# A change to a kernel

A Trainium2 kernel in raw Bass. Each change is traced through the code before it is run; then its result is given, and at the end why.

## The inputs

From the reference program:

~~~python
D_MODEL = 2048
BATCH = 1
SEQ = 256
DEPTH = 2
DEC_BATCH = 8
DEC_SEQ = 8
PAST_LEN = 2048
PAGE_SIZE = 128
N_MIXERS = 2
N_DELTA_LAYERS = (DEPTH + 1) // N_MIXERS
N_POOL_LAYERS = DEPTH // N_MIXERS
EXPAND = 2
D_INNER = EXPAND * D_MODEL
HEAD_DIM = 128
N_QK_HEADS = D_MODEL // HEAD_DIM
N_V_HEADS = D_INNER // HEAD_DIM
QK_DIM = N_QK_HEADS * HEAD_DIM
CONV_WIDTH = 4
CONV_DIM = 2 * QK_DIM + D_INNER
DELTA_IN_DIM = CONV_DIM + D_INNER + 2 * N_V_HEADS
CHUNK = 64
POOL_WINDOWS = (2, 4, 8, 16)
N_POOL_GROUPS = len(POOL_WINDOWS)
POOL_GROUP_DIM = D_INNER // N_POOL_GROUPS
POOL_BUF = max(POOL_WINDOWS) - 1
NORM_EPS = 1e-6
kernel_name = 'hybrid_gated_delta_pool_decoder_step'
_drawn_inputs = setup_inputs
def setup_inputs(seed: int = 0) -> dict:
    key = jax.random.key(seed)
    ks = jax.random.split(key, 20)
    f32 = jnp.float32
    nd, npl = N_DELTA_LAYERS, N_POOL_LAYERS
    dt = jnp.exp(jax.random.uniform(ks[7], (nd, N_V_HEADS), f32, np.log(1e-3), np.log(1e-1)))
    return {
        'x_prompt': jax.random.normal(ks[0], (BATCH, SEQ, D_MODEL), f32),
        'x_sample': jax.random.normal(ks[1], (DEC_BATCH, DEC_SEQ, D_MODEL), f32),
        'state_delta': 0.1 * jax.random.normal(ks[2], (nd, DEC_BATCH, N_V_HEADS, HEAD_DIM, HEAD_DIM), f32),
        'cache_conv': jax.random.normal(ks[3], (nd, DEC_BATCH, CONV_WIDTH - 1, CONV_DIM), f32),
        'cache_pool': jax.random.normal(ks[4], (npl, DEC_BATCH, POOL_BUF, D_INNER), f32),
        'norm_w': 1.0 + 0.02 * jax.random.normal(ks[5], (DEPTH, D_MODEL), f32),
        'final_norm_w': 1.0 + 0.02 * jax.random.normal(ks[6], (D_MODEL,), f32),
        'delta_w_in': jax.random.normal(ks[8], (nd, D_MODEL, DELTA_IN_DIM), f32) * D_MODEL ** -0.5,
        'delta_conv_w': jax.random.normal(ks[9], (nd, CONV_WIDTH, CONV_DIM), f32) * CONV_WIDTH ** -0.5,
        'delta_a_log': jnp.log(jax.random.uniform(ks[10], (nd, N_V_HEADS), f32, 1.0, 16.0)),
        'delta_dt_bias': dt + jnp.log(-jnp.expm1(-dt)),
        'delta_o_norm_w': 1.0 + 0.02 * jax.random.normal(ks[11], (nd, HEAD_DIM), f32),
        'delta_w_out': jax.random.normal(ks[12], (nd, D_INNER, D_MODEL), f32) * D_INNER ** -0.5,
        'pool_w_in': jax.random.normal(ks[13], (npl, D_MODEL, 2 * D_INNER), f32) * D_MODEL ** -0.5,
        'pool_w_group': jax.random.normal(ks[14], (npl, N_POOL_GROUPS, POOL_GROUP_DIM, POOL_GROUP_DIM), f32) * POOL_GROUP_DIM ** -0.5,
        'pool_scale': 1.0 + 0.02 * jax.random.normal(ks[15], (npl, D_INNER), f32),
        'pool_w_out': jax.random.normal(ks[16], (npl, D_INNER, D_MODEL), f32) * D_INNER ** -0.5,
    }
def setup_inputs(seed=0):
    import zlib
    import numpy as np
    out = dict(_drawn_inputs(seed))
    spreads = {}
    factors = {'final_norm_w': 2.789, 'delta_o_norm_w': 4.822, 'pool_scale': 6.801}
    for name, (base, spread) in spreads.items():
        noise = np.random.default_rng([zlib.crc32(name.encode()), seed]).standard_normal(out[name].shape)
        drawn = base * np.exp(spread * noise) if base else spread * noise
        out[name] = __import__('jax').numpy.asarray(drawn.astype(out[name].dtype))
    for name, factor in factors.items():
        out[name] = (out[name] * factor).astype(out[name].dtype)
    return out
~~~

## The kernel

This version passes the check below. Parts that the changes do not touch are left out, as marked.

~~~python
import concourse.bass as bass
from concourse import mybir
P = 128
NPT, NSEQ, SLEN = 256, 8, 8
T = NPT + NSEQ * SLEN
DM, DI = 2048, 4096
KT = DM // P
NH = DM // P
QKV = 2 * DM + DI
TAPS = 4
SW = SLEN + TAPS - 1
S_AT = NPT + TAPS - 1
# ... lines 13 to 23 left out
S_LEVELS = 3
PK = 4
LEAD = 2
# ... lines 27 to 29 left out
HEADS = 4
# ... lines 31 to 38 left out
def build(nc, x_prompt, x_sample, state_delta, cache_conv, cache_pool, norm_w, final_norm_w, delta_w_in,
          delta_conv_w, delta_a_log, delta_dt_bias, delta_o_norm_w, delta_w_out, pool_w_in, pool_w_group,
          pool_scale, pool_w_out, y_prompt, y_sample, new_sd_p, new_cc_p, new_cp_p, new_sd_s, new_cc_s, new_cp_s):
    def place(at, name, shape, dt=F32):
        size = 1 if dt == U8 else 4
        for n in shape:
            size *= n
        t = nc.alloc_sbuf_tensor_at(name, [P] + list(shape), dt, offset=at[0])
        at[0] += (size + 31) // 32 * 32
        return t
    m = [(nc.sbuf_base + 31) // 32 * 32]
    xhi = place(m, "xhi", [KT, T], F32R)
    xlo = place(m, "xlo", [KT, T], F32R)
    wraw = place(m, "wraw", [4, PK * 256])
    whi = place(m, "whi", [4, PK * 256], F32R)
    wlo = place(m, "wlo", [4, PK * 256], F32R)
    branch = place(m, "branch", [2 * KT, T])
    ident = place(m, "ident", [P])
# ... lines 57 to 82 left out
    lmat = place(a, "lmat", [5, P])
    xm = place(a, "xm", [5, P])
    ym = place(a, "ym", [5, P])
    p1 = place(a, "p1", [5, P])
# ... lines 87 to 108 left out
    tri_p = place(g, "tri_p", [P])
    tri_s = place(g, "tri_s", [P])
    blk_s = place(g, "blk_s", [P])
# ... lines 112 to 117 stand in the diff
    ge = place(g, "ge", [3, 32])
    gg = place(g, "gg", [3, 32])
    gcs = place(g, "gcs", [3, 32])
# ... lines 121 to 142 left out
    ps = nc.alloc_psum_tensor("ps", [P, 8, 512], F32)
    D0, D1, D2, D3 = (ps[:, n, :] for n in (4, 5, 6, 7))
# ... lines 145 to 147 left out
    def E(name):
        if name not in sems:
            sems[name] = nc.alloc_semaphore(name)
        return sems[name]
    w_in = delta_w_in[0].rearrange("(k p) c -> p k c", p=P)
# ... lines 153 to 159 left out
    def blocks(v, n):
        return v.rearrange("p (u c) -> p u c", u=n)
# ... lines 162 to 172 left out
    def load(sp, n, slot, halves):
# ... lines 174 to 176 left out
        for dst, src in halves:
            sp.dma_start(dst, src).then_inc(E(f"w_landed{slot}"), 16)
    def one_block(slot, w3, k0, c1):
        dst = wraw[:, slot, :].rearrange("p (k c) -> p k c", k=PK)
        return ((dst[:, 0:2, :], w3[:, k0:k0 + 2, bass.ds(c1, 256)]),
                (dst[:, 2:4, :], w3[:, k0 + 2:k0 + 4, bass.ds(c1, 256)]))
    def split_hi(act, n, slot, width=1024):
        act.wait_ge(E(f"w_landed{slot}"), (n - slot) * 8 + 32)
        if not (isinstance(n, int) and n < 4):
            act.wait_ge(E("w_used"), n - 3)
        nc.scalar.activation(whi[:, slot, 0:width], wraw[:, slot, 0:width], ACT.Copy).then_inc(E("w_hi"), 1)
    def split_lo(dve, n, slot, width=1024):
        dve.wait_ge(E("w_hi"), n + 1)
        nc.vector.tensor_tensor(wlo[:, slot, 0:width], wraw[:, slot, 0:width], whi[:, slot, 0:width].bitcast(F32),
                                ALU.subtract).then_inc(E("w_lo"), 1)
    def k_tile(slot, k_w, hi, lo, k_x, pair, first, last):
        mm = nc.tensor.matmul
        for h in range(2):
            w = slice(256 * k_w + P * h, 256 * k_w + P * h + P)
            o = ps[:, 2 * pair + h, 0:T]
            mm(o, whi[:, slot, w], hi[:, k_x, :], start=first, stop=False)
            mm(o, whi[:, slot, w], lo[:, k_x, :], start=False, stop=False)
            done = mm(o, wlo[:, slot, w], hi[:, k_x, :], start=False, stop=last)
        return done
    sq_tok = convout[:].rearrange("p n c -> p (n c)")[:, 0:768].rearrange("p (m c) -> p m c", m=2)
    with nc.Block() as block:
        @block.sync
        def _(sp):
            def two_blocks(slot, k0, c1, c2):
                dst = wraw[:, slot, :].rearrange("p (k c) -> p k c", k=PK)
                return ((dst[:, :, 0:P], w_in[:, k0:k0 + PK, bass.ds(c1, P)]),
                        (dst[:, :, P:2 * P], w_in[:, k0:k0 + PK, bass.ds(c2, P)]))
# ... lines 209 to 211 left out
            for src, r, n in ((norm_w.rearrange("n (k c) -> (n k) c", c=P), 0, 32),
                              (final_norm_w.rearrange("(k c) -> k c", c=P), 32, 16),
                              (pool_scale[0].rearrange("(k c) -> k c", c=P), 48, 32), (delta_o_norm_w, 80, 1)):
                sp.dma_start(vrow[r:r + n, :], src).then_inc(E("rows_in"), 16)
            for h in range(2):
                sp.dma_start(crow[:, h, :], delta_conv_w[0, 2 * h:2 * h + 2, :].rearrange(
                    "j (n c) -> (j n) c", c=P)).then_inc(E("rows_in"), 16)
# ... lines 219 to 226 stand in the diff
                for n0, n1, c0 in ((0, 1, i * P), (1, 2, i * P + DM), (2, 4, i * 256 + 2 * DM)):
                    sp.dma_start(cc_in[0:24, n0:n1, :].rearrange("p n c -> p (n c)"), cc[:, bass.ds(c0, (n1 - n0) * P)]
                                 ).then_inc(E("cc_landed"), 16)
            def head_piece(i, n, j):
                load(sp, n + j, j % 4, two_blocks(j, PK * j, i * P, i * P + DM) if j < 4 else
                     one_block(j % 4, w_in, PK * (j % 4), i * 256 + (2 * DM if j < 8 else QKV)))
# ... lines 233 to 250 left out
            def cache_store(i):
                sp.wait_ge(E("cc_out"), i + 1)
                s_rows, p_rows = new_cc_s[0].rearrange("b r c -> (b r) c"), new_cc_p[0, 0]
                for n0, n1, c0 in ((0, 1, i * P), (1, 2, i * P + DM), (2, 4, i * 256 + 2 * DM)):
                    v = cc_out[:, n0:n1, :].rearrange("p n c -> p (n c)")
                    sp.dma_start(s_rows[:, bass.ds(c0, (n1 - n0) * P)], v[0:24, :]).then_inc(E("cc_dma"), 16)
                    sp.dma_start(p_rows[:, bass.ds(c0, (n1 - n0) * P)], v[24:27, :]).then_inc(E("cc_dma"), 16)
# ... lines 258 to 305 left out
        def _(pool):
            gp = nc.gpsimd
            for t in (ident, mask_p, tri_p, blk_s):
                gp.memset(t[:], 0.0 if t in (ident, mask_p) else 1.0).then_inc(E("consts"), 1)
            gp.memset(ones[:], 1.0).then_inc(E("consts"), 1)
            gp.memset(minushalf[:], -0.5).then_inc(E("consts"), 1)
            gp.memset(lv[:], 1.0).then_inc(E("consts"), 1)
            gp.memset(seqmask[:], 1.0).then_inc(E("consts"), 1)
# ... lines 314 to 318 left out
            keep_where(ident[:], ident[:], 0, [[-1, P]], 1, 1.0, ALU.not_equal).then_inc(E("ident"), 1)
# ... lines 320 to 326 left out
            pool.wait_ge(E("ident"), 1)
            for h in range(2):
                gp.tensor_copy(shift[:, 64 * h:64 * h + 64], ident[:, 64:P]).then_inc(E("consts"), 1)
            pool.wait_ge(E("consts"), 16)
            for step, (base, pattern, cm) in enumerate(((0, [[-SLEN, NSEQ]], 1), (SLEN - 1, [[SLEN, NSEQ]], -1))):
# ... lines 332 to 344 left out
            gp.tensor_copy(level[:], lv[:]).then_inc(E("c_all"), 1)
            pool.wait_ge(E("x_lo"), KT)
            pool.wait_ge(E("ht_saved"), 16)
            gp.memset(convin[:, :, 0:TAPS - 1], 0.0).then_inc(E("conv_zero"), 1)
            for e in ("pe", "act", "dve"):
                pool.wait_ge(E(f"{e}_round"), 1)
            gp.memset(ud_s[:], 0.0)
            gp.memset(small[:], 0.0).then_inc(E("pool_round"), 1)
            def delta(n):
                rounds(pool, n)
                pool.wait_ge(E("ident"), 1)
                for u in range(5):
                    last = gp.tensor_tensor(xm[:, u, :], ident[:], ones[:], ALU.mult)
                last.then_inc(E("x_init"), 1)
                pool.wait_ge(E("sum_sb"), n)
                gp.tensor_tensor(small[:, 8:14], small[:, 0:6], minushalf[:, 0:6], ALU.pow).then_inc(E("rnorm"), 1)
                pool.wait_ge(E("rnorm"), n)
                pool.wait_ge(E("cur"), n)
                gp.tensor_tensor(small[:, 16:20].rearrange("p (v c) -> p v c", v=2),
                                 small[:, 8:10].rearrange("p (o c) -> p o c", o=1).to_broadcast([P, 2, 2]),
                                 cur[:, EGC:EGC + 4].rearrange("p (v c) -> p v c", v=2), ALU.mult)
                gp.tensor_tensor(small[:, 20:21], small[:, 10:11], cur[:, EGC + 4:EGC + 5], ALU.mult).then_inc(E("rqe"), 1)
                pool.wait_ge(E("dec"), n)
                pool.wait_ge(E("qk_r"), n)
                for v in range(2):
                    gp.tensor_tensor(amat[:, 2 * v:2 * v + 2, :], qk_r[:, 0:2, :], dec[:, 2 * v:2 * v + 2, :], ALU.mult)
                gp.tensor_tensor(amat[:, 4, :], qk_r[:, 2, :], dec[:, 4, :], ALU.mult).then_inc(E("a_mat"), 1)
                pool.wait_ge(E("k_tok"), n)
                gp.tensor_tensor(k_m[:], k_tok[:, 2:3, :].to_broadcast([P, NSEQ, P]), wide(seqmask[:], NSEQ), ALU.mult
# ... lines 374 to 376 left out
                gp.tensor_tensor(sv, sv, wide(cur[:, EGL + 4:EGL + 20], 16), ALU.mult).then_inc(E("s_scaled"), 1)
                pool.wait_ge(E("osum_sb"), n)
                gp.tensor_tensor(small[:, 32:37], small[:, 24:29], minushalf[:, 0:5], ALU.pow).then_inc(E("ro"), 1)
                pool.wait_ge(E("ro"), n)
                gp.tensor_tensor(small[:, 40:41], ones[:, 0:1], ones[:, 0:1], ALU.mult).then_inc(E("pool_round"), 1)
# ... lines 382 to 385 left out
        def _(act):
            sc = nc.scalar
            for k in range(0, KT, 2):
                act.wait_ge(E("tiles_t"), k + 1)
                sc.activation(ht[:, k, :], ps[:, 4 + k % 4, 0:T], ACT.Copy).then_inc(E("even_tiles"), 1)
# ... lines 391 to 393 left out
                sc.activation(sq[:, k % 4, :], ht[:, k, :], ACT.Square).then_inc(E("sq_even"), 1)
            act.wait_ge(E("odd_tiles"), KT // 2)
            act.dma_start(ht_dram, ht[:].rearrange("p k t -> p (k t)")).then_inc(E("ht_saved"), 16)
# ... lines 397 to 403 stand in the diff
            split_hi(act, HEADS, 0)
            split_hi(act, HEADS + 1, 1)
            act.wait_ge(E("gvec_in"), 32)
            sc.activation(gvec[:, 0, :], gvec[:, 0, :], ACT.Exp).then_inc(E("g_act"), 1)
            act.wait_ge(E("graw"), 1)
            sc.activation(gt[:], graw[:, :, 0:32], ACT.Tanh, scale=0.5).then_inc(E("g_act"), 1)
# ... lines 410 to 413 left out
            act.wait_ge(E("g_act"), 4)
            sc.activation(ge[:], ge[:], ACT.Ln, bias=1.0).then_inc(E("g_act"), 1)
            split_hi(act, HEADS + 2, 2)
# ... lines 417 to 427 stand in the diff
                return not isinstance(i, int)
            def qk_evac(i, used):
# ... lines 430 to 432 left out
                sc.activation(convin[:, 0:2, TAPS - 1:S_AT], ps[:, 0:2, 0:NPT], ACT.Copy)
                sc.activation(conv_strips(convin, 0, 2, TAPS - 1, SLEN), toks(ps[:, 0:2, NPT:T]), ACT.Copy
                              ).then_inc(E("qk_evac"), 1)
            def v_evac(i, used):
# ... lines 437 to 439 left out
                sc.activation(convin[:, 2:4, TAPS - 1:S_AT], ps[:, 2:4, 0:NPT], ACT.Copy)
                sc.activation(conv_strips(convin, 2, 4, TAPS - 1, SLEN), toks(ps[:, 2:4, NPT:T]), ACT.Copy
                              ).then_inc(E("v_evac"), 1)
            def z_evac(i, used):
# ... lines 444 to 446 left out
                sc.activation(zraw[:], ps[:, 0:2, 0:T], ACT.Copy).then_inc(E("z_evac"), 1)
            def cc_evac(i):
# ... lines 449 to 451 left out
                sc.activation(conv_strips(convin, 0, 4, 0, TAPS - 1),
                              D0[:, 384:480].rearrange("p (n b r) -> p n b r", n=4, b=NSEQ), ACT.Copy
                              ).then_inc(E("cc_evac"), 1)
            def cc_tail(i):
# ... lines 456 to 459 left out
                sc.activation(tail[:, :, 0:24].rearrange("p n (b r) -> p n b r", b=NSEQ),
                              conv_strips(convin, 0, 4, SLEN, TAPS - 1), ACT.Copy)
                sc.activation(tail[:, :, 24:27], convin[:, :, NPT:NPT + 3], ACT.Copy).then_inc(E("tail"), 1)
            def cc_store(i):
                if loop_of(i):
# ... lines 465 to 470 stand in the diff
                    last = sc.activation(dst[:, 4, :], D1[:, 0:P], ACT.Copy)
                last.then_inc(E(name), 1)
# ... lines 473 to 475 left out
            def delta(n, split, cached, next_decays):
# ... lines 477 to 483 left out
                for q in range(2):
                    sc.activation(samp[:, q, :].rearrange("p (o b s) -> p o b s", o=2, b=NSEQ),
                                  sample_cols(q, q + 1).to_broadcast([P, 2, NSEQ, SLEN]), ACT.Copy)
                sc.activation(samp[:, 2, :].rearrange("p (o b s) -> p o b s", o=2, b=NSEQ), sample_cols(2, 4), ACT.Copy
# ... lines 488 to 490 left out
                for q, bank in ((1, D1), (0, D0)):
# ... lines 492 to 500 left out
                sc.activation(k_t[:], blocks(D3[:, 0:384], 3), ACT.Copy)
                sc.activation(kq_in[:, 0, :], D3[:, 256:320], ACT.Copy)
                sc.activation(kq_in[:, 1, :], samp[:, 0, 0:64], ACT.Copy).then_inc(E("k_t"), 1)
                split(3)
                act.wait_ge(E("xt"), (n - 1) * LEVELS + 1)
                copy_units(ym, "y", True)
                act.wait_ge(E("at_ps"), n)
                sc.activation(a_t[:, 0:4, :], blocks(D2, 4), ACT.Copy)
# ... lines 509 to 515 stand in the diff
                    copy_units(ym, "y", k < S_LEVELS)
                    if k == 2:
                        act.wait_ge(E("ksqs_ps"), n)
                        sc.activation(ksqs[:], blocks(D3[:, 0:256], 2), ACT.Copy).then_inc(E("ksqs"), 1)
                act.wait_ge(E("u0_ps"), n)
                sc.activation(u_m[:], blocks(D1[:, 0:384], 3), ACT.Copy).then_inc(E("u0"), 1)
# ... lines 522 to 526 left out
                sc.activation(s_p[:], blocks(D0[:, 0:256], 2), ACT.Copy).then_inc(E("s0"), 1)
                split(9)
                act.wait_ge(E("u1_ps"), n)
                sc.activation(u_m[:, 0:2, :], blocks(D2[:, 0:256], 2), ACT.Copy).then_inc(E("u1"), 1)
# ... lines 531 to 533 left out
                for u in range(5):
                    sc.activation(p1[:, u, :], o_m[:, u, :], ACT.Square, accum_out=small[:, 48 + u:49 + u]
# ... lines 536 to 538 left out
                sc.activation(small[:, 60:61], ones[:, 0:1], ACT.Copy).then_inc(E("act_round"), 1)
            act.wait_ge(E("x_lo"), KT)
            act.wait_ge(E("ht_saved"), 16)
# ... lines 542 to 548 stand in the diff
            cc_store(0)
            for j in range(10, 12 + LEAD):
                split_hi(act, HEADS + j, j % 4)
            z_evac(0, HEADS + 12)
            act.wait_ge(E("t_exp"), 1)
            decays(1)
            sc.activation(small[:, 61:62], ones[:, 0:1], ACT.Copy).then_inc(E("act_round"), 1)
            with act.Fori(1, NH) as i:
                def split(j, i=i):
                    split_hi(act, i * 12 + (HEADS + LEAD + j), (LEAD + j) % 4)
                    if j == 3:
                        qk_evac(i, i * 12 + (HEADS + 4))
                    if j == 8:
                        v_evac(i, i * 12 + (HEADS + 8))
# ... lines 563 to 566 left out
                z_evac(i, i * 12 + (HEADS + 12))
            delta(NH, lambda j: None, lambda: None, lambda: None)
        @block.vector
        def _(dve):
            v = nc.vector
            for k in range(1, KT, 2):
                dve.wait_ge(E("tiles_t"), k + 1)
                v.tensor_copy(ht[:, k, :], ps[:, 4 + k % 4, 0:T]).then_inc(E("odd_tiles"), 1)
# ... lines 575 to 580 left out
            v.tensor_scalar(vecs[:, V_SCALE:V_O + 1], ps[:, 1, V_SCALE:V_O + 1], 0.5, None, ALU.mult).then_inc(E("vecs"), 1)
            cw = ps[:, 2, 0:256].rearrange("p (t n) -> p t n", t=TAPS)
# ... lines 583 to 589 left out
            v.tensor_scalar(rb[:], ps[:, 0, 0:T], 1.0 / DM, EPS, ALU.mult, ALU.add).then_inc(E("ms"), 1)
# ... lines 591 to 594 left out
            def low_x(k):
                dve.wait_ge(E("x_hi"), k + 1)
                v.tensor_tensor(xlo[:, k, :], sq[:, k % 4, :], xhi[:, k, :].bitcast(F32), ALU.subtract
                                ).then_inc(E("x_lo"), 1)
            for k in range(KT):
                if k >= 4:
                    dve.wait_ge(E("x_lo"), k - 3)
                v.scalar_tensor_tensor(sq[:, k % 4, :], ht[:, k, :], vecs[:, k:k + 1], rb[:], ALU.mult, ALU.mult
# ... lines 603 to 618 stand in the diff
            v.tensor_tensor(gy[:], graw[:, :, 32:64], gvec[:, 1:2, :].to_broadcast([P, 3, 32]), ALU.add).then_inc(E("gy"), 1)
            split_lo(dve, HEADS + 2, 2)
            split_lo(dve, HEADS + 3, 3)
            dve.wait_ge(E("g_act"), 2)
            def put(col0, src):
                v.tensor_copy(table[:, :, col0:col0 + 4].rearrange("p h (v c) -> p h v c", v=2),
                              src[:, 0:2, :].rearrange("p c (h v) -> p h v c", v=2))
                for q in range(2):
                    last = v.tensor_copy(table[64 * q:64 * q + 64, :, col0 + 4],
                                         src[64 * q:64 * q + 64, 2, :].rearrange("p (h v) -> p h v", v=2)[:, :, q])
# ... lines 629 to 639 left out
            split_lo(dve, HEADS + 4, 0)
            split_lo(dve, HEADS + 5, 1)
            v.tensor_scalar(gy[:], gt[:], -0.5, -0.5, ALU.mult, ALU.add)
            v.tensor_scalar(ge[:], gt[:], 0.25, 0.25, ALU.mult, ALU.add).then_inc(E("g_vec"), 1)
# ... lines 644 to 650 stand in the diff
            v.tensor_tensor(gt[:], gl3, gcs[:], ALU.subtract).then_inc(E("g_vec"), 1)
            put(GC, gcs)
            v.tensor_copy(table[:, :, EGL:EGL + 4].rearrange("p h (c v) -> p h c v", v=2),
                          gl3[:, 0:2, :].rearrange("p c (h v) -> p h c v", v=2))
            v.tensor_copy(table[:, :, EGL + 4:EGL + 20].rearrange("p h (b v) -> p h b v", v=2),
                          D3[:, 0:256].rearrange("p (b h v) -> p h b v", b=NSEQ, v=2))
            dve.wait_ge(E("g_vec"), 5)
# ... lines 658 to 665 stand in the diff
            def conv_weights(i):
                v.tensor_copy(cwcur[:], convw[:, bass.ds(i, 1), :, :].rearrange("p h q t -> p (h q) t"))
                v.tensor_copy(gc_next[:], table[:, bass.ds(i, 1), GC:GC + 5].rearrange("p h c -> p (h c)")
# ... lines 669 to 690 left out
            def delta(n, d, split, conv_next, weights_next, decays_next):
# ... lines 692 to 708 left out
                v.tensor_scalar(vb[:, 4, :], D1[:, 384:512], cur[:, HBETA + 4:HBETA + 5], None, ALU.mult).then_inc(E("vb"), 1)
                dve.wait_ge(E("rnorm"), n)
                v.tensor_tensor(k_tok[:], blocks(D1[:, 0:384], 3), wide(small[:, 11:14], 3), ALU.mult).then_inc(E("k_tok"), 1)
# ... lines 712 to 721 left out
                v.tensor_tensor(qk_r[:], blocks(D1[:, 0:384], 3), wide(small[:, 8:11], 3), ALU.mult).then_inc(E("qk_r"), 1)
# ... lines 723 to 725 left out
                v.copy_predicated(xm[:], level[:, 0:1, :].to_broadcast([P, 5, P]), lmat[:]).then_inc(E("x"), 1)
# ... lines 727 to 771 left out
                v.tensor_tensor(o_m[:, 1:4:2, :], blocks(D0[:, 0:256], 2), o_m[:, 1:4:2, :], ALU.add).then_inc(E("o_all"), 1)
                conv_next(1, 0)
                dve.wait_ge(E("s1_ps"), n)
                for q in range(2):
                    last = v.scalar_tensor_tensor(s_p[:, q, :], s_p[:, q, :], cur[:, EGL + 2 + q:EGL + 3 + q],
                                                  D1[:, P * q:P * q + P], ALU.mult, ALU.add)
# ... lines 778 to 796 left out
                dve.wait_ge(E("ot_ps"), n)
                b = branch[:, bass.ds(d * 2, 2), :]
# ... lines 799 to 805 stand in the diff
            for half in range(2):
                for j in range(TAPS):
                    conv(0, half, j)
            decay_exponents(0)
            v.tensor_copy(small[:, 62:63], ones[:, 0:1]).then_inc(E("dve_round"), 1)
            with dve.Fori(1, NH) as i:
                delta(i, i - 1, lambda j, i=i: split_lo(dve, i * 12 + (HEADS + LEAD + j), (LEAD + j) % 4),
# ... lines 813 to 815 left out
        def _(pe):
            mm = nc.tensor.matmul
            tr = nc.tensor.transpose
            def one(out, lhsT, rhs):
                return mm(out, lhsT, rhs, start=True, stop=True)
            pe.wait_ge(E("ident"), 1)
            pe.wait_ge(E("x_in"), 48)
            for k in range(KT):
                if k >= 4:
                    pe.wait_ge(E("odd_tiles" if k % 2 else "even_tiles"), (k - 4) // 2 + 1)
                b = ps[:, 4 + k % 4, :]
                tr(b[:, 0:P], xtok[:, 0, P * k:P * k + P], ident[:])
                tr(b[:, P:2 * P], xtok[:, 1, P * k:P * k + P], ident[:])
                tr(b[:, 2 * P:T], xtok[0:64, 2, P * k:P * k + P], ident[0:64, 0:64]).then_inc(E("tiles_t"), 1)
                if k == 3:
                    pe.wait_ge(E("rows_in"), 96)
                    tr(ps[:, 1, 0:V_O + 1], vrow[0:V_O + 1, :], ident[0:V_O + 1, 0:V_O + 1]).then_inc(E("vecs_ps"), 1)
                    for h in range(2):
                        last = tr(ps[:, 2, P * h:P * h + P], crow[:, h, :], ident[:])
                    last.then_inc(E("vecs_ps"), 1)
                if k >= 3:
# ... lines 837 to 839 left out
                    mm(ps[:, 0, 0:T], ones[:], sq[:, q % 4, :], start=q == 0, stop=False).then_inc(E("sq_used"), 1)
            for q in range(KT - 3, KT):
                pe.wait_ge(E("sq_odd" if q % 2 else "sq_even"), q // 2 + 1)
                mm(ps[:, 0, 0:T], ones[:], sq[:, q % 4, :], start=False, stop=q == KT - 1).then_inc(E("sq_used"), 1)
            for k in range(KT):
# ... lines 845 to 858 stand in the diff
            pe.wait_ge(E("ms"), 1)
            def project(i, at, count):
                for p in range(at, at + count):
                    job, k = p // KT, p % KT
                    n = i * 12 + (HEADS + p // PK)
                    if k == 0 and not isinstance(i, int):
                        pe.wait_ge(E(("z_evac", "v_evac", "qk_evac")[job]), i if job < 2 else i + 1)
                    if k == 0 and isinstance(i, int) and job == 2:
                        pe.wait_ge(E("qk_evac"), 1)
                    if k % PK == 0:
                        pe.wait_ge(E("w_lo"), n + 1)
                    last = k_tile((p // PK) % 4, k % PK, xhi, xlo, k, job % 2, k == 0, k == KT - 1)
                    if k % PK == PK - 1:
                        last.then_inc(E("w_used"), 1)
            def cache_in(i):
                for q in range(4):
                    last = tr(D0[:, 384 + 24 * q:408 + 24 * q], cc_in[0:24, q, :], ident[0:24, 0:24])
                last.then_inc(E("cc_t"), 1)
            def cache_out(i):
                pe.wait_ge(E("tail"), i + 1)
                pe.wait_ge(E("ident"), 1)
                for q in range(4):
                    last = tr(D3[0:27, P * q:P * q + P], tail[:, q, :], ident[:])
                last.then_inc(E("cc_o"), 1)
            pe.wait_ge(E("gtail"), 1)
            pe.wait_ge(E("consts"), 16)
            one(D1[:, 0:64], shift[:], gtail[:]).then_inc(E("g_pe"), 1)
            project(0, 0, 16)
            pe.wait_ge(E("gg"), 1)
            for q in range(3):
                one(D2[:, 32 * q:32 * q + 32], (tri_p if q < 2 else tri_s)[:], gg[:, q, :])
            for q in range(3):
                one(D2[:, 96 + 32 * q:128 + 32 * q], (ones if q < 2 else blk_s)[:], gg[:, q, :])
            one(D3[:, 0:256], ones[0:64, :], gsb[0:64, :, :].rearrange("p b h -> p (b h)")).then_inc(E("g_pe"), 1)
            project(0, 16, 8)
            pe.wait_ge(E("gct"), 1)
            tr(D1[0:80, 0:P], gct[:], ident[:]).then_inc(E("g_pe"), 1)
# ... lines 896 to 905 stand in the diff
            def delta(n, fill, cached_landed, cached_in, cached_out, cached_gone):
                fill(10)
# ... lines 908 to 910 left out
                tr(D0[:, 0:P], silu[:, 0, 0:P], ident[:])
                tr(D0[:, P:2 * P], silu[:, 0, P:2 * P], ident[:])
                tr(D0[:, 2 * P:3 * P], samp[:, 0, :], ident[:])
                cached_in()
                tr(D1[:, 0:P], silu[:, 1, 0:P], ident[:])
                tr(D1[:, P:2 * P], silu[:, 1, P:2 * P], ident[:])
                tr(D1[:, 2 * P:3 * P], samp[:, 1, :], ident[:])
                tr(D1[:, 3 * P:4 * P], samp[:, 2, :], ident[:])
                for u in range(4):
                    last = tr(D2[:, P * u:P * u + P], silu[:, 2 + u // 2, P * (u % 2):P * (u % 2) + P], ident[:])
# ... lines 921 to 923 left out
                for u in range(3):
                    last = tr(D3[:, P * u:P * u + P], k_tok[:, u, :], ident[:])
# ... lines 926 to 929 left out
                for u in range(3):
                    last = one(D0[:, P * u:P * u + P], k_t[:, u, :], k_t[:, u, :])
                last.then_inc(E("kk_ps"), 1)
                pe.wait_ge(E("vb"), n)
                for u in range(3):
                    q = silu[:, 0, P * u:P * u + P] if u < 2 else samp[:, 0, :]
                    last = one(D1[:, P * u:P * u + P], q, k_t[:, u, :])
                last.then_inc(E("qk_ps"), 1)
                fill(3)
                def units(dst0, dst1, lhs, rhs, name, samples):
                    for u in range(5 if samples else 4):
# ... lines 941 to 946 stand in the diff
                        last = tr(o, src[:, u, :], ident[:])
                    last.then_inc(E(name), 1)
                pe.wait_ge(E("x"), (n - 1) * LEVELS + 1)
                turned(D0, D1, xm, "xt", True)
                fill(1)
                pe.wait_ge(E("a_mat"), n)
                turned(D2, D3, amat, "at_ps", True)
# ... lines 954 to 960 stand in the diff
                        pe.wait_ge(E("a_t"), n)
                    units(D2, D3, p1, xm, f"lx{k}", s)
                    fill(2 if k == 1 else 1)
                    pe.wait_ge(E("x"), (n - 1) * LEVELS + (k + 1))
                    turned(D0, D1, xm, "xt", s)
                    if k == 2:
                        pe.wait_ge(E("state_landed"), n * 32)
                        pe.wait_ge(E("x"), (n - 1) * LEVELS + 3)
                        for b in range(NSEQ):
                            if b == NSEQ // 2:
                                fill(1)
                            for q in range(2):
                                o = D3[:, 0:256].rearrange("p (m v b s) -> p m v b s", m=2, v=2, b=NSEQ)[:, :, q, b, :]
                                last = one(o, s_s[:, b, q, :], kq_in[:, :, SLEN * b:SLEN * b + SLEN])
                        last.then_inc(E("ksqs_ps"), 1)
                    if k == 3:
                        pe.wait_ge(E("ksqs"), n)
                        for q in range(2):
                            last = tr(D3[:, 256 + P * q:384 + P * q], ksqs[:, q, :], ident[:])
# ... lines 980 to 992 left out
                one(D0[:, 0:256], k_tok[:, 0, :], ud[:].rearrange("p v c -> p (v c)")).then_inc(E("s0_ps"), 1)
# ... lines 994 to 997 left out
                one(D1[:, 256:512], silu[:, 0, P:2 * P], sp2).then_inc(E("ksqs1"), 1)
# ... lines 999 to 1012 left out
                one(D1[:, 0:256], k_tok[:, 1, :], ud[:].rearrange("p v c -> p (v c)")).then_inc(E("s1_ps"), 1)
# ... lines 1014 to 1030 left out
                one(D2[:, 0:1], ident[:], ones[:, 0:1]).then_inc(E("pe_round"), 1)
# ... lines 1032 to 1052 left out
    def norm_act(act, r, tiles):
        act.wait_ge(E("ms"), r + 1)
        nc.scalar.activation(rb2[:], rb2[:], ACT.Sqrt).then_inc(E("rms"), 1)
        for k in range(tiles):
            act.wait_ge(E("xnorm"), KT * r + k + 1)
            nc.scalar.activation(xhi[:, k, :], xn[:, k % 4, :], ACT.Copy).then_inc(E("x_hi"), 1)
    def norm_scale(dve, r):
        dve.wait_ge(E("ssum"), 10 * r)
        nc.vector.tensor_scalar(rb2[:], D0[:, 0:T], 1.0 / DM, EPS, ALU.mult, ALU.add).then_inc(E("ms"), 1)
# ... lines 1062 to 1067 left out
    def output_projection(first, w3, job0, r):
        last_phase = r == 2
        split_base = 8 * (r - 1)
        with nc.Block() as block:
# ... lines 1072 to 1100 left out
            def _(act):
                sc = nc.scalar
                for half in range(2):
                    for ch in range(4):
# ... lines 1105 to 1107 left out
                        sc.activation(xhi[:, 4 * ch:4 * ch + 4, :], branch[:, k0:k0 + 4, :], ACT.Copy).then_inc(E("b_hi"), 1)
# ... lines 1109 to 1135 left out
            def _(dve):
# ... lines 1137 to 1140 left out
                for half in range(2):
                    for ch in range(4):
                        k0 = KT * half + 4 * ch
                        dve.wait_ge(E("b_hi"), split_base + 4 * half + ch + 1)
                        v.tensor_tensor(xlo[:, 4 * ch:4 * ch + 4, :], branch[:, k0:k0 + 4, :],
                                        xhi[:, 4 * ch:4 * ch + 4, :].bitcast(F32), ALU.subtract).then_inc(E("b_lo"), 1)
                    clipped = last_phase and half == 1
                    def job(i, jb, count, half=half):
# ... lines 1149 to 1155 left out
                        v.tensor_tensor(tiles, ps[:, 2 * jb:2 * jb + 2, 0:T], tiles, ALU.add).then_inc(E(f"free{jb}"), 1)
# ... lines 1157 to 1169 left out
            def _(pe):
                mm = nc.tensor.matmul
                def add_squares(jb, i, stop=False):
                    pe.wait_ge(E("sqp"), i * 2 + (9 * (r - 1) + 1 + jb))
                    mm(D0[:, 0:T], ones[:], sqp[:, 1 - jb, 0, :], start=False, stop=False)
                    mm(D0[:, 0:T], ones[:], sqp[:, 1 - jb, 1, :], start=False, stop=stop).then_inc(E("ssum"), 1)
                pe.wait_ge(E("sqp"), 9 * (r - 1) + 1)
                mm(D0[:, 0:T], ones[:], sqp[:, 1, 0, :], start=True, stop=False).then_inc(E("ssum"), 1)
# ... lines 1178 to 1190 left out
                if last_phase:
                    for k in range(KT):
# ... lines 1193 to 1199 left out
                        nc.tensor.transpose(b[0:64, 2 * P:3 * P], x[:, 2 * P:T], ident[:]).then_inc(E("tiles_t"), 1)
    output_projection(OUT_A, w_out, 0, 1)
    with nc.Block() as block:
# ... lines 1203 to 1227 left out
        def _(pool):
            gp = nc.gpsimd
            gp.memset(ubuf[:, :, 0:PB], 0.0).then_inc(E("pool_zero"), 1)
# ... lines 1231 to 1233 left out
            gp.memset(rcount[:, :, PB:PB + 1], 1.0).then_inc(E("rcount"), 1)
        @block.scalar
        def _(act):
            sc = nc.scalar
            norm_act(act, 1, KT)
            for c, name in enumerate(("ptail", "cp_out")):
                sc.activation(small[:, 8 + c:9 + c], ones[:, 0:1], ACT.Copy).then_inc(E(name), 1)
            for gi in range(NG):
# ... lines 1242 to 1244 left out
                with act.Fori(0, 4) as t:
# ... lines 1246 to 1254 left out
                    sc.activation(pool_strips(ubuf, PB, SLEN), toks(ps[:, 0:2, NPT:T]), ACT.Copy).then_inc(E("free0"), 1)
# ... lines 1256 to 1258 left out
                    sc.activation(ptail[:, :, 64:79], ubuf[:, :, NPT:NPT + PB], ACT.Copy).then_inc(E("ptail"), 1)
# ... lines 1260 to 1263 left out
                    sc.activation(phi[:, bass.ds(t * 2, 2), :], pooled[:], ACT.Copy).then_inc(E("p_hi"), 1)
                    act.wait_ge(E("cp_o"), t + (g4 + 2))
                    act.wait_ge(E("cp_dma"), t * 32 + (32 * g4 + 16))
                    sc.activation(cp_out[0:79, :], D2[0:79, 0:256], ACT.Copy).then_inc(E("cp_out"), 1)
# ... lines 1268 to 1275 left out
                    sc.activation(ztanh[:], ps[:, 2:4, 0:T], ACT.Tanh, scale=0.5).then_inc(E("ztanh"), 1)
# ... lines 1277 to 1279 left out
        def _(dve):
# ... lines 1281 to 1293 left out
            for gi, win in enumerate(WINDOWS):
# ... lines 1295 to 1300 left out
                with dve.Fori(0, 4) as t:
# ... lines 1302 to 1305 left out
                    src, at = ubuf, t * adds + sums_before(gi)
                    for a in range(adds):
                        n = PW - (2 << a) + 1
                        dst = (ws_a, ws_b)[a % 2]
# ... lines 1310 to 1313 left out
                        src = dst
# ... lines 1315 to 1352 left out
        def _(pe):
            for c, name in enumerate(("cp_t", "cp_o")):
                nc.tensor.matmul(D3[:, c:c + 1], ident[:], ones[:, 0:1], start=True, stop=True).then_inc(E(name), 1)
# ... lines 1356 to 1415 left out
~~~

## The check

Each version is built for the chip and then run in the instruction-level simulator with its race detector on. The run must end, and the outputs must be finite and agree with the reference within bounds. A version can fail by a data race, a semaphore race, a deadlock, NaN or inf, wrong values, a read of memory that it has not written, or a refusal by the build. The simulator fills memory that was never written with NaN and refuses most reads of bytes that still belong to an earlier tile.

## Change 1, to the kernel above

~~~diff
--- before.py
+++ after.py
@@ -112,6 +112,7 @@
     shift = place(g, "shift", [P])
     graw = place(g, "graw", [3, 64])
     gtail = place(g, "gtail", [64])
+    gfeat = place(g, "gfeat", [T])
     gvec = place(g, "gvec", [2, 32])
     gt = place(g, "gt", [3, 32])
     gy = place(g, "gy", [3, 32])
@@ -219,8 +220,8 @@
             sp.dma_start(gvec[:, 0, :], delta_a_log[0].partition_broadcast(P)).then_inc(E("gvec_in"), 16)
             sp.dma_start(gvec[:, 1, :], delta_dt_bias[0].partition_broadcast(P)).then_inc(E("gvec_in"), 16)
             for j in range(4):
-                dst = wraw[:, j, 0:256].rearrange("p (k c) -> p k c", k=PK)
-                src = w_in[:, PK * j:PK * j + PK, QKV + DI:QKV + DI + 64]
+                dst = wraw[:, j, 0:512].rearrange("p (k c) -> p k c", k=PK)
+                src = w_in[:, PK * j:PK * j + PK, QKV + DI - 64:QKV + DI + 64]
                 load(sp, j, j, ((dst[:, 0:2, :], src[:, 0:2, :]), (dst[:, 2:4, :], src[:, 2:4, :])))
             def cache_rows(i):
                 cc = cache_conv[0].rearrange("b r c -> (b r) c")
@@ -397,7 +398,7 @@
             act.wait_ge(E("ms"), 1)
             sc.activation(rb[:], rb[:], ACT.Sqrt).then_inc(E("rms"), 1)
             for n in range(4):
-                split_hi(act, n, n, 256)
+                split_hi(act, n, n, 512)
             for k in range(KT):
                 act.wait_ge(E("xnorm"), k + 1)
                 sc.activation(xhi[:, k, :], sq[:, k % 4, :], ACT.Copy).then_inc(E("x_hi"), 1)
@@ -417,11 +418,13 @@
             split_hi(act, HEADS + 3, 3)
             split_hi(act, HEADS + 4, 0)
             split_hi(act, HEADS + 5, 1)
+            split_hi(act, HEADS + 6, 2)
             act.wait_ge(E("t_raw"), 1)
             tv = table[:, :, 0:30].rearrange("p h (t u) -> p h t u", u=5)
             sc.activation(tv[:, :, 4, :], tv[:, :, 0, :], ACT.Exp)
             sc.activation(tv[:, :, 5, :], tv[:, :, 5, :], ACT.Exp)
             sc.activation(table[:, :, EGL:EGL + 20], table[:, :, EGL:EGL + 20], ACT.Exp).then_inc(E("t_exp"), 1)
+            split_hi(act, HEADS + 7, 3)
             act.wait_ge(E("gcr"), 1)
             act.dma_start(gc_dram, gcr[0:80, :]).then_inc(E("delta_out"), 16)
             def loop_of(i):
@@ -465,6 +468,8 @@
                     act.wait_ge(E("cc_dma"), i * 96)
                 act.wait_ge(E("cc_o"), i + 1)
                 sc.activation(cc_out[0:27, :, :], blocks(D3[0:27, :], 4), ACT.Copy).then_inc(E("cc_out"), 1)
+            def halves(v, k):
+                return v.rearrange("p (j h b) -> p j h b", h=2, b=1 << k)[:, :, 1, :]
             def copy_units(dst, name, samples):
                 last = sc.activation(dst[:, 0:4, :], blocks(D0, 4), ACT.Copy)
                 if samples:
@@ -509,7 +514,10 @@
                 sc.activation(a_t[:, 4, :], D3[:, 0:P], ACT.Copy).then_inc(E("a_t"), 1)
                 for k in range(1, LEVELS):
                     act.wait_ge(E("lp"), (n - 1) * (LEVELS - 1) + k)
-                    copy_units(p1, "p", k < S_LEVELS)
+                    last = sc.activation(halves(p1[:, 0:4, :].rearrange("p u c -> p (u c)"), k), halves(D0, k), ACT.Copy)
+                    if k < S_LEVELS:
+                        last = sc.activation(halves(p1[:, 4, :], k), halves(D1[:, 0:P], k), ACT.Copy)
+                    last.then_inc(E("p"), 1)
                     if k < 6:
                         split(3 + k)
                     act.wait_ge(E("xt"), (n - 1) * LEVELS + (k + 1))
@@ -542,7 +550,7 @@
             act.wait_ge(E("conv_zero"), 1)
             qk_evac(0, HEADS + 4)
             cc_evac(0)
-            for j in range(6, 10):
+            for j in range(8, 10):
                 split_hi(act, HEADS + j, j % 4)
             v_evac(0, HEADS + 8)
             cc_tail(0)
@@ -603,16 +611,19 @@
                                        ).then_inc(E("xnorm"), 1)
                 if k == 1:
                     for n in range(4):
-                        split_lo(dve, n, n, 256)
+                        split_lo(dve, n, n, 512)
                 if k >= 1:
                     low_x(k - 1)
             low_x(KT - 1)
             split_lo(dve, HEADS, 0)
             split_lo(dve, HEADS + 1, 1)
             dve.wait_ge(E("w_used"), 4)
-            v.tensor_copy(graw[:, 0:2, :], blocks(D0[:, 0:128], 2))
-            v.tensor_copy(gtail[:], D0[:, 128:192]).then_inc(E("gtail"), 1)
+            v.tensor_copy(gfeat[:], ps[:, 3, 0:T]).then_inc(E("gfeat"), 1)
             dve.wait_ge(E("g_pe"), 1)
+            gates = blocks(D0[:, 0:3 * P], 3)[:, :, 64:P]
+            v.tensor_copy(graw[:, 0:2, :], gates[:, 0:2, :])
+            v.tensor_copy(gtail[:], gates[:, 2, :]).then_inc(E("gtail"), 1)
+            dve.wait_ge(E("g_pe"), 2)
             v.tensor_copy(graw[:, 2, :], D1[:, 0:64]).then_inc(E("graw"), 1)
             dve.wait_ge(E("graw"), 1)
             dve.wait_ge(E("gvec_in"), 32)
@@ -644,7 +655,7 @@
             dve.wait_ge(E("g_vec"), 3)
             put(NBETA, gy)
             put(HBETA, ge)
-            dve.wait_ge(E("g_pe"), 2)
+            dve.wait_ge(E("g_pe"), 3)
             gc3, gl3 = blocks(D2[:, 0:96], 3), blocks(D2[:, 96:192], 3)
             v.tensor_copy(gcs[:], gc3).then_inc(E("g_vec"), 1)
             dve.wait_ge(E("g_vec"), 4)
@@ -658,8 +669,10 @@
             put(DEC, gt).then_inc(E("t_raw"), 1)
             dve.wait_ge(E("t_raw"), 1)
             v.tensor_scalar(blocks(gct[:], NH), table[:, :, GC:GC + 5], -1.0, None, ALU.mult).then_inc(E("gct"), 1)
-            dve.wait_ge(E("g_pe"), 3)
+            split_lo(dve, HEADS + 6, 2)
+            dve.wait_ge(E("g_pe"), 4)
             v.tensor_copy(gcr[0:80, :], D1[0:80, 0:P]).then_inc(E("gcr"), 1)
+            split_lo(dve, HEADS + 7, 3)
             dve.wait_ge(E("t_exp"), 1)
             v.tensor_tensor(table[:, :, NBE:NBE + 5], table[:, :, NBETA:NBETA + 5], table[:, :, EGC:EGC + 5], ALU.mult
                             ).then_inc(E("table"), 1)
@@ -799,7 +812,7 @@
                 v.scalar_tensor_tensor(b[:, :, 0:NPT], blocks(D0, 2), vecs[:, V_O:V_O + 1], gate[:, :, 0:NPT], ALU.mult, ALU.mult)
                 v.scalar_tensor_tensor(b[:, :, NPT:T], blocks(D1[:, 0:P], 2), vecs[:, V_O:V_O + 1], gate[:, :, NPT:T],
                                        ALU.mult, ALU.mult).then_inc(E("dve_round"), 1)
-            for j in range(6, 12 + LEAD):
+            for j in range(8, 12 + LEAD):
                 split_lo(dve, HEADS + j, j % 4)
             dve.wait_ge(E("table"), 1)
             conv_weights(0)
@@ -845,14 +858,16 @@
                 if k % 4 == 0:
                     pe.wait_ge(E("w_lo"), k // 4 + 1)
                 pe.wait_ge(E("x_lo"), k + 1)
-                for q, c0 in enumerate((0, P, T - P)):
-                    w = slice(64 * (k % 4), 64 * (k % 4) + 64)
-                    o = D0[:, 64 * q:64 * q + 64]
-                    mm(o, xhi[:, k, c0:c0 + P], whi[:, k // 4, w], start=k == 0 and q == 0, stop=False, skip_group_check=True)
-                    mm(o, xhi[:, k, c0:c0 + P], wlo[:, k // 4, w], start=False, stop=False, skip_group_check=True)
-                    last = mm(o, xlo[:, k, c0:c0 + P], whi[:, k // 4, w], start=False, stop=k == KT - 1, skip_group_check=True)
+                w, o = slice(P * (k % 4), P * (k % 4) + P), ps[:, 3, 0:T]
+                mm(o, whi[:, k // 4, w], xhi[:, k, :], start=k == 0, stop=False)
+                mm(o, whi[:, k // 4, w], xlo[:, k, :], start=False, stop=False)
+                last = mm(o, wlo[:, k // 4, w], xhi[:, k, :], start=False, stop=k == KT - 1)
                 if k % 4 == 3:
                     last.then_inc(E("w_used"), 1)
+            pe.wait_ge(E("gfeat"), 1)
+            for q, c0 in enumerate((0, P, T - P)):
+                last = tr(D0[:, P * q:P * q + P], gfeat[:, c0:c0 + P], ident[:])
+            last.then_inc(E("g_pe"), 1)
             pe.wait_ge(E("w_used"), 4)
             pe.wait_ge(E("vecs"), 1)
             pe.wait_ge(E("convw"), 1)
@@ -896,10 +911,10 @@
             pe.wait_ge(E("t_raw"), 1)
             pe.wait_ge(E("cc_landed"), 48)
             cache_in(0)
-            project(0, 24, 16)
+            project(0, 24, 12)
             pe.wait_ge(E("cc_evac"), 1)
             cache_out(0)
-            project(0, 40, 8)
+            project(0, 36, 12)
             pe.wait_ge(E("gcr"), 1)
             pe.wait_ge(E("cc_out"), 1)
             one(D2[:, 0:1], ident[:], ones[:, 0:1]).then_inc(E("pe_round"), 1)
@@ -941,6 +956,8 @@
                         o = dst0[:, P * u:P * u + P] if u < 4 else dst1[:, 0:P]
                         last = one(o, lhs[:, u, :], rhs[:, u, :])
                     last.then_inc(E(name), 1)
+                def upper(v, k):
+                    return v.rearrange("p (j h b) -> p j h b", h=2, b=1 << k)[:, :, 1, :]
                 def turned(dst0, dst1, src, name, samples):
                     for u in range(5 if samples else 4):
                         o = dst0[:, P * u:P * u + P] if u < 4 else dst1[:, 0:P]
@@ -954,7 +971,10 @@
                 for k in range(1, LEVELS):
                     s = k < S_LEVELS
                     pe.wait_ge(E("y"), (n - 1) * LEVELS + k)
-                    units(D0, D1, lmat, ym, "lp", s)
+                    for u in range(5 if s else 4):
+                        o = D0[:, P * u:P * u + P] if u < 4 else D1[:, 0:P]
+                        last = one(upper(o, k), lmat[:, u, :], upper(ym[:, u, :], k))
+                    last.then_inc(E("lp"), 1)
                     fill(1)
                     pe.wait_ge(E("p"), (n - 1) * (LEVELS - 1) + k)
                     if k == 1:
~~~

### Trace

1. The hunks in order:
 - Setup: `gfeat` [320] fp32, 1280 bytes, enters arena `g`; later `g` buffers move up.
 - SP: the gate weight loads widen from 64 to 128 columns, in `wraw[:, j, 0:512]`.
 - ACT prologue: `split_hi(act, n, n, 512)`; splits HEADS+6 and HEADS+7 move ahead of the `t_raw` and `gcr` waits.
 - ACT delta: `halves` is added; the `p1` copies become half copies of D0 and D1; the later split loop starts at 8.
 - DVE prologue: 512-wide splits; `gfeat` is copied from bank 3; gates are read from D0 after `g_pe` 1; later `g_pe` waits rise by one; two splits move; the late loop starts at 8.
 - PE: the gate product goes to bank 3 as features by tokens, then three transposes into D0; project is cut 12 + 12 instead of 16 + 8; `lp` matmuls use half the columns.

2. Gate weights. The slice `QKV + DI - 64:QKV + DI + 64` is 12224 to 12352 of a width of 8192 + 4096 + 64 = 12352, so it is in bounds. `dst` is 4 blocks of 128 = 512 words, and `w` is `slice(P * (k % 4), ...)`, last 384:512. The splits cover 512. Each load still makes two DMAs, hence 32 on `w_landed`. Closed.

3. Gate matmul. `mm(o, whi[...], xhi[:, k, :])` has K=128, M=128, N=320, all F32R as in `k_tile`, with fp32 output of 1280 bytes in one bank. `start` is only at k=0, `stop` only at k=15. The three products whi·xhi, whi·xlo and wlo·xhi match the old ones. Bank 3 next belongs to project job 1 (p=16 to 31, pair 1). PE passes `pe.wait_ge(E("gfeat"), 1)` before any project call, and DVE increments `gfeat` on the copy from bank 3. The copy waits for `w_used` 4, carried by the k=15 matmul. Closed by those two waits.

4. Transposes. Feature rows 64 to 127 are the original 64 gate columns. `tr(D0[:, P*q:...], gfeat[:, c0:c0+P], ident[:])` with c0 = 0, 128, 192 gives tokens by features; `[:, :, 64:P]` picks the old columns. For q=2, tokens 192 to 319 match the old third group, so `gtail` and `shift` see the same rows. D0's earlier tile use ended before `x_lo` could complete, because normalized tiles read the evacuated `ht`. PE next writes D1 after `gtail` 1, by which time both D0 gate copies are complete on the in-order vector queue. No engine writes D0 during those copies.

5. `g_pe` values. PE increments for transposes (1), shift (2), chunk sums (3) and `gct` (4). DVE waits 1, 2, 3, 4 at the matching reads. Shift also needs `gtail`, which DVE gives after its first wait. All increments come from PE, whose matmuls the Trainium skill's tensor engine page says complete in program order. No printed wait has a stale count.

6. Moved splits: can they form a cycle? HEADS+6 is n=10, slot 2. It waits `w_landed2` 8*8+32 = 96, the third load in the slot, and `w_used` 7. PE gives 5 to 8 in `project(0, 0, 16)`, needing `w_lo` 5 to 8 from n=4 to 7, which DVE issues earlier. n=11 waits `w_used` 8 and the third load of slot 3.
 DVE's n=10 split follows `gct` and waits `w_hi` 11, which ACT issues before its `t_raw` wait. DVE's n=11 split follows `gcr`; ACT issues that hi split after `t_raw` and before waiting `gcr`. No cycle arises.
 Could SP load j=6 or 7 behind `cache_store(0)`, whose position is left out? The passing PE order needed j through 9 before `cache_out(0)`, hence before `cc_out`, so these loads cannot depend on that store.

7. Project cut. `project(0, 24, 12)` uses n=10, 11, 12. p=32 waits `qk_evac` 1. ACT does `qk_evac(0)`, `cc_evac(0)`, then n=12 and 13, needing `w_used` 9 and 10 from the earlier project. `cache_in` precedes this project, so `cc_evac` can proceed. p=31 makes `w_used` 12, enough for `v_evac(0, HEADS + 8)`, after which `tail` frees `cache_out(0)`. The second call runs p=36 to 47, n=13 to 15. ACT splits n=14 onward only after `cc_store(0)`, which needs `cache_out`, which needs only n ≤ 13. Each of j=0 to 13 is still split once on both engines, in order. Closed.

8. Level arithmetic. `one` is lhsT.T @ rhs. With xm=X and ym=X.T, `lp` = L.T X.T = (X L).T, and `lx` = p1.T @ xm = X L X. A row of `lx` depends only on the same-numbered column of `p1`. Which rows does the level mask keep? Its construction is left out. The matrix orientation follows from printed code: `amat` is query by key, multiplied by `dec`, then turned into `a_t`; X is likewise turned into ym after every level, including the last. `copy_predicated(xm, level 0, lmat)` places L into X in the same orientation. This supports lower triangular X, where the merge updates upper-half rows and lower-half columns. Upper-half columns of `p1` are then sufficient, and undefined lower rows of `lx` are discarded by the predicate.

9. Half views. At k=1, `upper` gives [128, 32, 2] per unit: columns 2, 3, 6, 7, up to 126, 127. At k=3 it is [128, 8, 8]; at k=6 it is [128, 1, 64], columns 64 to 127. D0 as 512 words gives the four units' same columns, with j=4 at k=6. Partitions stay in dim 0; only element steps change. The output is fp32 within one bank. Every half that ACT reads was just written by `lp`. Unit 4 is handled only for k=1, 2 on both sides. `last` in ACT carries `p` once per level; ScalarE is strict FIFO, so its final increment follows the D0 copy too.

10. Unwritten `p1` halves. PE still reads `p1[:, u, :]` whole. At level 1 of round 1, columns 0, 1, 4, 5 and so on have no printed write under the name `p1`. Are those bytes undefined? From round 2 they hold the previous Square results, or halves written at other levels. For round 1 it depends on what arena `a` lies over, and the placements are left out. The waits on `x_lo` and `ht_saved` before writing `convin`, and on all rounds before clearing `ud_s`, show that delta buffers reuse prologue bytes. Finite stale bytes would affect only the discarded rows of step 8. This exposure cannot be closed completely from the printed code, since coverage of every partition is unseen.

11. WAR on `p1`: ACT's next half copy follows `lp`, itself behind `y`, behind `xt`, behind the previous `lx`. PE therefore finished reading before overwrite. D0 is rewritten by `turned` only after `p` and then `x`. The total of arena `g` is not printed; its growth is 1280 bytes, and its overlay boundary is left out too.

12. Weighing: gate data, counters, bank order and half-column algebra all agree. The riskiest access is PE reading whole `p1` in round 1. The discarded-row algebra protects the values, and arena reuse suggests initialized bytes without proving it. The forecast is a pass, with a first-round unwritten read as the leading alternative.

Verdict before the run: it passes the check (chance of passing: 68 in 100).

### Result

The version read memory that it had not written, or went out of bounds.

~~~text
RuntimeError: Attempt to read data for sbuf tensor p1_83 (id: 40) accessed memory that's potentially conflicting with
  - sq_99 (line 46, 
~~~

## Trying a fix

Step 10 found this fault: PE reads `p1` whole after ACT wrote only its upper halves at level 1. The message's `p1_83` bytes still belong to `sq_99`; "line 46" belongs to that second entry, where the text is cut. Every lower half needs a write before the first `lx`.

~~~diff
--- before.py
+++ after.py
@@ -515,8 +515,11 @@
                 for k in range(1, LEVELS):
                     act.wait_ge(E("lp"), (n - 1) * (LEVELS - 1) + k)
-                    last = sc.activation(halves(p1[:, 0:4, :].rearrange("p u c -> p (u c)"), k), halves(D0, k), ACT.Copy)
-                    if k < S_LEVELS:
-                        last = sc.activation(halves(p1[:, 4, :], k), halves(D1[:, 0:P], k), ACT.Copy)
-                    last.then_inc(E("p"), 1)
+                    if k == 1:
+                        copy_units(p1, "p", True)
+                    else:
+                        last = sc.activation(halves(p1[:, 0:4, :].rearrange("p u c -> p (u c)"), k), halves(D0, k), ACT.Copy)
+                        if k < S_LEVELS:
+                            last = sc.activation(halves(p1[:, 4, :], k), halves(D1[:, 0:P], k), ACT.Copy)
+                        last.then_inc(E("p"), 1)
                     if k < 6:
                         split(3 + k)
~~~

At level 1 the five units of `p1` are now written whole. The lower columns come from the first `xt` turn, still in `D0` and `D1`, so they are written and finite. `p` still rises once per level, and the write stays behind `lp`. Half products and later half copies remain. The main risk is the unseen level mask, whose discarding of lower rows the values need, or a second fault in the gate path. Chance of passing: 84 in 100.

The patched version passed the check.

The run confirms that whole-unit `p1` copies at k=1 satisfy the check; the patched version was not run on a chip. The lower columns get leftover `xt` values, which reach only the same-numbered rows of `lx`. That the predicate discards those rows rests on the level mask, which is left out, and on the outputs, which agree. If it does, the patch only quiets the check and changes no kept value. It gives up the half copy at level 1 in every round. One whole write of `p1` on ACT before its `Fori` loop is another place, untested.

## Why change 1 failed

The rule is the stated check: it "refuses most reads of bytes that still belong to an earlier tile". For most reads, a buffer placed over another needs a write of its own to every column that a reader takes. Previously `copy_units(p1, "p", ...)` wrote every unit whole before PE read it, which protected the same PE line. A stale column of `p1` reaches only the same-numbered row of `lx`, so likely only the checker objects; no chip run shows it.

The trace in hindsight. Step 10 asked whether the bytes were undefined, and step 12 let "arena reuse suggests initialized bytes" weigh towards a pass. That inference runs backwards: under the stated check, reuse is itself a way to fail. Finite stale data and discarded rows answer the wrong-values question, not this one. With no earlier write to those columns, either kind of byte is refused: never written, or an earlier buffer's.

The printed code shows the gap: column 0 is in no upper half at any level from k=1 on, so no half copy could cover it. Only the message settles that no left-out line writes those columns first, and that `sq` lies under them, since the placements are left out. Step 10's remark about "coverage of every partition" was beside the point: the gap is in columns. The half-column algebra of step 8 is supported by the run of the patched version: its lower columns at k=1 hold leftover `xt` values instead of the product, and the outputs still agree.

To carry over. When a change narrows the writes to a buffer but leaves a reader at full width, list the bytes written under that name before the first read. Under this check, neither bytes never written nor bytes left by an earlier buffer count as written, even if the result discards them.
